# A change to a kernel

A Trainium2 kernel in Tile for eight cores. Each change is traced through the code before it is run; then its result is given, and at the end why.

## The inputs

From the reference program:

~~~python
D_MODEL = 1024
BATCH = 1
SEQ = 256
DEPTH = 2
GRID_W = 64
CTX_LEN = 256
D_FF = 2816
H_RET = 4
RET_DV = D_MODEL // H_RET
RET_DK = RET_DV // 2
RET_CHUNK = 128
H_DIFF = 8
DIFF_DV = D_MODEL // H_DIFF
DIFF_DH = DIFF_DV // 2
Q_BLOCK = 128
ROPE_BASE = 10000.0
RET_DECAY_EXP0 = 5.0
EPS = 1e-6
N_MOD = 9
SPLIT_SIZES = (H_RET * RET_DK, H_RET * RET_DK, H_RET * RET_DV, H_RET * RET_DV,
               H_DIFF * 2 * DIFF_DH, H_DIFF * 2 * DIFF_DH, H_DIFF * DIFF_DV, 2 * D_MODEL)
SPLIT_POINTS = tuple(int(v) for v in np.cumsum(SPLIT_SIZES)[:-1])
IN_WIDTH = int(sum(SPLIT_SIZES))
kernel_name = "hybrid_retention_diffattn_dit_block"
_drawn_inputs = setup_float32
def setup_float32(seed: int = 0) -> dict:
    key = jax.random.key(0)
    ks = jax.random.split(key, 15)
    f32 = jnp.float32
    nrm = lambda k, shape, s: s * jax.random.normal(k, shape, f32)
    decay0 = jnp.log(2.0 ** (RET_DECAY_EXP0 + jnp.arange(H_RET, dtype=f32)) - 1.0)
    return {
        "x": nrm(ks[0], (BATCH, SEQ, D_MODEL), 1.0),
        "c": nrm(ks[1], (BATCH, D_MODEL), 1.0),
        "ctx": nrm(ks[2], (BATCH, CTX_LEN, D_MODEL), 1.0),
        "c_ctx": nrm(ks[3], (D_MODEL,), 1.0),
        "w_ada": nrm(ks[4], (DEPTH, D_MODEL, N_MOD * D_MODEL), D_MODEL ** -0.5),
        "b_ada": nrm(ks[5], (DEPTH, N_MOD * D_MODEL), 0.02),
        "norm_w": 1.0 + nrm(ks[6], (DEPTH, 6, D_MODEL), 0.02),
        "ffn_w_in": nrm(ks[7], (DEPTH, 2, D_MODEL, 2 * D_FF), D_MODEL ** -0.5),
        "ffn_w_out": nrm(ks[8], (DEPTH, 2, D_FF, D_MODEL), D_FF ** -0.5),
        "w_in": nrm(ks[9], (DEPTH, D_MODEL, IN_WIDTH), D_MODEL ** -0.5),
        "w_out": nrm(ks[10], (DEPTH, D_MODEL, D_MODEL), D_MODEL ** -0.5),
        "ret_decay_logit": decay0[None, None, :] + nrm(ks[11], (DEPTH, 2, H_RET), 0.1),
        "ret_gn_w": 1.0 + nrm(ks[12], (DEPTH, H_RET * RET_DV), 0.02),
        "diff_lambda": nrm(ks[13], (DEPTH, 4, DIFF_DH), 0.1),
        "diff_subln_w": 1.0 + nrm(ks[14], (DEPTH, DIFF_DV), 0.02),
    }
def setup_float32(seed=0):
    import zlib
    import numpy as np
    out = dict(_drawn_inputs(seed))
    spreads = {}
    factors = {'ret_gn_w': 5.383, 'diff_lambda': 3.055, 'diff_subln_w': 4.861}
    for name, (base, spread) in spreads.items():
        noise = np.random.default_rng([zlib.crc32(name.encode()), seed]).standard_normal(out[name].shape)
        drawn = base * np.exp(spread * noise) if base else spread * noise
        out[name] = jnp.asarray(drawn.astype(out[name].dtype))
    for name, factor in factors.items():
        out[name] = (out[name] * factor).astype(out[name].dtype)
    return out
def setup_inputs():
    return {k: jnp.asarray(v).astype(jnp.bfloat16) for k, v in setup_float32(0).items()}
~~~

## The kernel

This version passes the check below. Parts that the changes do not touch are left out, as marked.

~~~python
import math
import numpy as np
import ml_dtypes
import concourse.bass as bass
from concourse import mybir
from concourse.kernels.custom_comms import mesh
BF = mybir.dt.bfloat16
F32 = mybir.dt.float32
I32 = mybir.dt.int32
ACT = mybir.ActivationFunctionType
OP = mybir.AluOpType
# ... lines 12 to 17 stand in the diff
DFF = 2816
FT = ((0, 128), (128, 128), (256, 96))
AX8 = ("core_a", "core_b", "hbm")
def input_shard_spec():
    return {
        "x": (None, AX8, None),
        "ctx": (None, AX8, None),
        "c": (None, AX8),
        "c_ctx": (AX8,),
        "w_ada": (None, AX8, None),
# ... lines 28 to 30 left out
NTAB = 512 + 1024
def _const_table():
    tab = np.zeros((128, NTAB), np.float64)
    t = np.arange(256)
    p = np.arange(128)
    ang = t[None, :] * (10000.0 ** (-(p % 64) / 64.0))[:, None]
    sgn = np.where(p < 64, 1.0, -1.0)[:, None]
    tab[:, 0:256] = np.cos(ang)
    tab[:, 256:512] = np.sin(ang) * sgn
    rc = (p // 32) % 2
    pos = np.where(rc[:, None] == 0, t[None, :] // 64, t[None, :] % 64)
    ang = pos * (10000.0 ** (-(p % 16) / 16.0))[:, None]
    tab[:, 512:768] = np.cos(ang) * 0.125
    tab[:, 768:1024] = np.cos(ang)
    tab[:, 1024:1280] = np.sin(ang) * 0.125
# ... lines 46 to 105 stand in the diff
            n = (9216 - lo) // 1024
            for i in range(n):
                a = lo + i * 1024
                load(t[:, a:a + 1024], ins["w_ada"][l][:, a:a + 1024])
            adas[l] = t
        def load_ffn_in(l, i):
            t = wp.tile([128, 8, 704], BF, tag=f"fi{(2 * l + i) % 3}", name=f"fi{l}{i}")
            src = ins["ffn_w_in"][l, i].rearrange("(k p) c -> p k c", p=128)
            for k in range(0, 8, 4):
                for h in range(2):
                    load(t[:, k:k + 4, h * 352:(h + 1) * 352],
                         src[:, k:k + 4, bass.ds(pid * 352 + h * DFF, 352)])
            wins[l, i] = t
        def load_ffn_out(l, i):
            t = wp.tile([128, 3, D], BF, tag=f"fo{(2 * l + i) % 3}", name=f"fo{l}{i}")
            src = ins["ffn_w_out"][l, i]
            load(t[:, 0:2, :], src[0:256, :].rearrange("(k p) c -> p k c", p=128))
            load(t[0:96, 2, :], src[256:352, :])
            wouts[l, i] = t
        hd = pid // 2
        odd = pid % 2
        def load_mix(l):
            t = wp.tile([128, 8, 1280], BF, tag="mw", name=f"mw{l}")
            src = ins["w_in"][l].rearrange("(k p) c -> p k c", p=128)
            offs = [hd * 128, hd * 128 + 512, pid * 128 + 3072, pid * 128 + 4096,
                    pid * 128 + 1024, None, pid * 128 + 5120, pid * 128 + 2048,
# ... lines 132 to 138 stand in the diff
            mixo[l] = o
        load_ffn_in(0, 0)
        load_ffn_out(0, 0)
        load_ada(0)
        dl = cp.tile([128, 2, 2], BF, name="dl")
        lamv = cp.tile([128, 2, 4, 64], BF, name="lamv")
        wg = cp.tile([128, 2, 2, 128], BF, name="wg")
        for l in range(2):
            load(dl[:, l, :], ins["ret_decay_logit"][l][:, bass.ds(hd, 1)]
                 .rearrange("a b -> b a").partition_broadcast(128))
            load(lamv[:, l, :, :], ins["diff_lambda"][l].unsqueeze(0).partition_broadcast(128))
            load(wg[:, l, 0, :], ins["ret_gn_w"][l:l + 1, bass.ds(pid * 128, 128)].partition_broadcast(128))
            load(wg[:, l, 1, :], ins["diff_subln_w"][l:l + 1, :].partition_broadcast(128))
        load(tab[:], tabd[:, :])
        load_mix(0)
        depth[0] = 2
        load_ffn_in(0, 1)
        load_ffn_out(0, 1)
        load_ada(1)
        load_ffn_in(1, 0)
        load_ffn_out(1, 0)
        load_mix(1)
        load_ffn_in(1, 1)
        load_ffn_out(1, 1)
# ... lines 163 to 173 stand in the diff
        S.activation(th0[:], ct_sb[:], ACT.Tanh, scale=0.5)
        sc = cp.tile([128, 2], F32, name="sc")
        V.scalar_tensor_tensor(sc[:], th0[:], 1.0, ct_sb[:], op0=OP.add, op1=OP.mult)
# ... lines 177 to 205 stand in the diff
            m = mod[l]
            V.scalar_tensor_tensor(tmp[:], m[:, (3 * b + 1) * 8:(3 * b + 2) * 8, :], 1.0,
# ... lines 208 to 220 stand in the diff
                Gt = ap.tile([128, 8, 32], BF, tag=f"coG{s}", name="co")
                S.copy(Gt[:], tmp[:, :, s].unsqueeze(2).broadcast_to([128, 8, 32]))
                coef["G", l, b, s] = Gt
# ... lines 224 to 235 stand in the diff
            for it in range(2):
                a = sp.tile(shape, F32, tag="nw_a" + tag, name="nw_a")
                V.tensor_mul(a[:], y[:], y[:])
                V.scalar_tensor_tensor(a[:], a[:], -0.5, m, op0=OP.mult, op1=OP.mult)
                if it == 0:
                    y2 = sp.tile(shape, F32, tag="nw_y" + tag, name="nw_y2")
                    V.scalar_tensor_tensor(y2[:], a[:], 1.5, y[:], op0=OP.add, op1=OP.mult)
                    y = y2
# ... lines 244 to 284 stand in the diff
                        PE.matmul(ps[:, c2, :], lhsT=wt(i, c), rhs=rhs(i),
                                  start=(i == 0), stop=(i == len(kt) - 1))
# ... lines 287 to 317 stand in the diff
                              start=(k == 0), stop=(k == 7))
            return ps
        def mix(l, s, hT, full):
            isx = s == 0
            w = mixw[l]
# ... lines 323 to 332 stand in the diff
                    S.copy(raw[:], ps[:])
                    t1 = mp.tile([128, 2, 256], BF, tag="t1", name="t1")
                    t2 = mp.tile([128, 2, 256], BF, tag="t2", name="t2")
                    if nm == "r":
                        V.tensor_mul(t1[:], raw[:], cosr.unsqueeze(1).broadcast_to([128, 2, 256]))
# ... lines 338 to 344 stand in the diff
                    V.tensor_add(o[:], t1[:], t2[:])
                elif nm == "d" and full:
                    S.mul(o[:, 0, :], ps[:, 0, :], 0.125)
                    S.copy(o[:, 1, :], ps[:, 1, :])
                else:
# ... lines 350 to 373 stand in the diff
            krT, kdT = qk["r"][:, n - 1, :], qk["d"][:, n - 1, :]
            kv[s] = (krT, kdT, vt)
            if not full:
                return None
            qrT, qdT = qk["r"][:, 0, :], qk["d"][:, 0, :]
            srcs = [kv[1] + (mcx[l],), kv[0] + (mxx[l],)] if isx else [kv[1] + (mxx[l],)]
# ... lines 380 to 449 stand in the diff
            V.tensor_copy(mT[:], pT[:])
# ... lines 451 to 453 left out
        def setup_mix():
            dlf = cp.tile([128, 4], F32, name="dlf")
            V.tensor_copy(dlf[:], dl[:].rearrange("p l d -> p (l d)"))
            dab = cp.tile([128, 4], F32, name="dab")
            V.tensor_scalar(dab[:], dlf[:], -1.0, None, op0=OP.mult)
            V.tensor_tensor(dab[:], dab[:], dlf[:], op=OP.max)
# ... lines 460 to 466 left out
            lsum = cp.tile([128, 4], F32, name="lsum")
            V.tensor_reduce(lsum[:], lprod[:].rearrange("p l a d -> p (l a) d"), axis=AX.X, op=OP.add)
            S.activation(lsum[:], lsum[:], ACT.Exp)
            nlam = cp.tile([128, 2], F32, name="nlam")
# ... lines 471 to 473 left out
            for l in range(2):
                V.tensor_scalar(nlam[:, l:l + 1], nlam[:, l:l + 1], -lam_init[l], None, op0=OP.add)
            wgs = cp.tile([128, 2, 2, 128], BF, name="wgs")
# ... lines 477 to 484 stand in the diff
            mxx, mcx, mk = {}, {}, {}
            for l in range(2):
                mxx[l] = cp.tile([128, 2, 256], BF, name=f"mxx{l}")
                mcx[l] = cp.tile([128, 2, 256], BF, name=f"mcx{l}")
            for i, (dst, sgn, off, cmp) in enumerate(((mxx, 1.0, 0.0, OP.is_ge), (mxx, -1.0, 0.0, OP.is_le),
                                                      (mcx, 1.0, 256.0, None), (mcx, -1.0, 256.0, None))):
                dd = qp.tile([128, 2, 256], F32, tag=f"src{i % 2}", name="dd")
                V.tensor_scalar(dd[:], dist[:], sgn, off, op0=OP.mult, op1=OP.max if cmp else OP.add)
                if cmp:
                    mk = mp.tile([128, 2, 256], BF, tag="raw", name="mk")
                    V.tensor_scalar(mk[:], dist[:], 0.0, None, op0=cmp)
                for l in range(2):
# ... lines 497 to 500 left out
                    if i % 2:
                        V.tensor_add(dst[l][:], dst[l][:], e[:])
            P_.update(lg=lg, nlam=nlam, wgs=wgs, mxx=mxx, mcx=mcx)
        ada(0, 0, 16, adaA)
        coef_ab(0, 0)
        hs = {s: pre(0, 0, s) for s in (1, 0)}
        for l in range(2):
            last = l == 1
            ys = {}
            ys[1] = ffn(l, 0, 1, hs[1])
            if l == 0:
                ada(0, 16, 72, adas[0])
                coef_g(0, 0)
                coef_ab(0, 1)
            ys[0] = ffn(l, 0, 0, hs[0])
            post(l, 0, 1, ys[1])
            hs[1] = pre(l, 1, 1)
            if l == 0:
                setup_mix()
                coef_g(0, 1)
                coef_ab(0, 2)
                coef_g(0, 2)
            post(l, 0, 0, ys[0])
            hs[0] = pre(l, 1, 0)
            ys[1] = mix(l, 1, hs[1], not last)
            ys[0] = mix(l, 0, hs[0], True)
            if l == 0:
                ada(1, 0, 72, adas[1])
            if not last:
                post(l, 1, 1, ys[1])
# ... lines 531 to 533 left out
            if not last:
                ys[1] = ffn(l, 1, 1, hs[1])
            ys[0] = ffn(l, 1, 0, hs[0])
            if l == 0:
                coef_ab(1, 0)
                coef_g(1, 0)
                coef_ab(1, 1)
                coef_g(1, 1, (0,))
                coef_ab(1, 2, (0,))
                coef_g(1, 2, (0,))
            if not last:
                post(l, 2, 1, ys[1])
                hs[1] = pre(l + 1, 0, 1)
            post(l, 2, 0, ys[0])
            if not last:
# ... lines 549 to 561 stand in the diff
~~~

## The check

Each version is built for the chip and then run in the instruction-level simulator with its race detector on. The run must end, and the outputs must be finite and agree with the reference within bounds. A version can fail by a data race, a semaphore race, a deadlock, NaN or inf, wrong values, a read of memory that it has not written, or a refusal by the build. The simulator fills memory that was never written with NaN and refuses most reads of bytes that still belong to an earlier tile. Tile gives a tile its slot at its first write; tiles of one tag take their slots in the order in which the code first writes them, while other ready work may be reordered; a deadlock over slots is found when the kernel is built.

## Change 1, to the kernel above

~~~diff
--- before.py
+++ after.py
@@ -12,6 +12,8 @@
 AX = mybir.AxisListType
 G8 = [list(range(8))]
 EPS = 1e-6
+RC2, RCA, RCB = 0.37551552, -3.3344152, 4.9974213
+MAGIC = float(0x5F3759DF)
 D = 1024
 NCT = 8
 T = 256
@@ -46,60 +48,207 @@
     tab[:, 1280:1536] = np.sin(ang)
     return tab.astype(ml_dtypes.bfloat16)
 def _ident_table():
-    tab = np.zeros((128, 384), np.float64)
+    tab = np.zeros((128, 576), np.float64)
     tab[:, 0:128] = np.eye(128)
-    tab[:, 128:256] = 1.0
+    tab[:, 128:256] = 1.0 / D
+    tab[:, 512:576] = 1.0
+    hi = float(np.float64(EPS).astype(ml_dtypes.bfloat16))
+    tab[0, 384:512], tab[1, 384:512] = hi, EPS - hi
     for m in range(128):
         first = (m // 16) % 2 == 0
         tab[m + 16 if first else m - 16, 256 + m] = -1.0 if first else 1.0
     return tab.astype(ml_dtypes.bfloat16)
+class _Eng:
+    def __init__(self, rec, real, name):
+        self._r, self._e, self._n = rec, real, name
+    def __getattr__(self, m):
+        f = getattr(self._e, m)
+        return lambda *a, **k: self._r.add(self._n, f, m, a, k)
+def _is_ap(x):
+    return hasattr(x, "tensor") and hasattr(x, "shape")
+def _n(x):
+    return int(np.prod(list(x.shape)[1:])) if len(x.shape) > 1 else 1
+def _psum(x):
+    return x.space == bass.MemoryType.PSUM
+class _Rec:
+    LAT = {"PE": 200, "DVE": 150, "ACT": 155, "POOL": 0, "SP": 0, "GP": 200}
+    def __init__(self):
+        self.ops, self.hist, self.slots, self.first = [], {}, {}, {}
+    def tile(self, pool, bufs, shape, dt, tag=None, name=None):
+        t = pool.tile(shape, dt, tag=tag or name, name=name)
+        key = (id(pool), tag or name)
+        seq = self.slots.setdefault(key, [])
+        nm = t[:].tensor.name
+        if len(seq) >= bufs:
+            self.first[nm] = seq[-bufs]
+        seq.append(nm)
+        return t
+    def add(self, eng, f, m, args, kw, reads=None, writes=None, dur=None, done=None, dma=0):
+        if reads is None:
+            out = kw.get("out", args[0] if args else None)
+            writes = [out] + ([kw["accum_out"]] if kw.get("accum_out") is not None else [])
+            rest = list(args[(0 if "out" in kw else 1):]) + [v for k, v in kw.items() if k not in ("out", "accum_out")]
+            reads = [a for a in rest if _is_ap(a)]
+        if dur is None:
+            dur = self.cost(eng, m, writes[0], reads, kw)
+        i = len(self.ops)
+        deps = set()
+        for a in reads:
+            deps.update(j for j, w in self.hist.get(a.tensor.name, ()) if w)
+        for a in writes:
+            nm = a.tensor.name
+            h = self.hist.get(nm)
+            if h is None and nm in self.first:
+                deps.update(j for j, _ in self.hist.get(self.first[nm], ()))
+            deps.update(j for j, _ in (h or ()))
+        for a, w in [(a, False) for a in reads] + [(a, True) for a in writes]:
+            self.hist.setdefault(a.tensor.name, []).append((i, w))
+        self.ops.append(dict(e=eng, f=f, m=m, a=args, k=kw, d=dur, done=done if done is not None else dur, deps=deps, dma=dma))
+        return i
+    @staticmethod
+    def cost(eng, m, out, reads, kw):
+        n = _n(out)
+        if eng == "PE":
+            n = _n(kw["rhs"]) if "rhs" in kw else int(reads[0].shape[0])
+            return max(n, 32) / 1.95
+        n = max([n] + [_n(r) for r in reads])
+        if eng == "ACT":
+            return 51 + n / 1.2 + (0 if _psum(reads[0]) else 43) + (60 if kw.get("accum_out") is not None else 0)
+        if eng == "DVE":
+            sb = not any(_psum(r) for r in reads if _n(r) > 1) and not _psum(out)
+            two = sb and all(mybir.dt.size(r.dtype) == 2 for r in reads + [out] if _n(r) > 1)
+            if m in ("tensor_mul", "tensor_add", "tensor_sub", "tensor_tensor"):
+                n = n / 2 if two else n
+            elif m in ("tensor_scalar", "tensor_copy"):
+                n = n / 4 if two else (n / 2 if sb else n)
+            elif m == "reciprocal":
+                n = 8 * n
+            return 69 + n / 0.96
+        return 300
+    def emit(self):
+        ops = self.ops
+        n = len(ops)
+        succ = [[] for _ in range(n)]
+        for i, o in enumerate(ops):
+            for j in o["deps"]:
+                succ[j].append(i)
+        bl = [0.0] * n
+        for i in range(n - 1, -1, -1):
+            o = ops[i]
+            t = o["done"] + self.LAT[o["e"]]
+            bl[i] = max([t] + [bl[j] + t for j in succ[i]])
+        left = [len(o["deps"]) for o in ops]
+        fin = [0.0] * n
+        free = dict.fromkeys(self.LAT, 0.0)
+        dma = 0.0
+        sp_next = [i for i, o in enumerate(ops) if o["e"] == "SP"]
+        spp = 0
+        ready = {i for i in range(n) if left[i] == 0}
+        order = []
+        while ready:
+            best, bk = None, None
+            cand = []
+            for i in ready:
+                o = ops[i]
+                if o["e"] == "SP" and i != sp_next[spp]:
+                    continue
+                est = free[o["e"]]
+                for j in o["deps"]:
+                    p = ops[j]
+                    same = p["e"] == o["e"]
+                    lat = 0 if same and o["e"] == "PE" else self.LAT[p["e"]]
+                    if p["done"] == p["d"] and same and o["e"] in ("POOL", "SP"):
+                        lat = 0
+                    est = max(est, fin[j] + lat)
+                cand.append((est, i))
+            m = min(c[0] for c in cand)
+            est, i = max((c for c in cand if c[0] <= m + 30), key=lambda c: bl[c[1]])
+            o = ops[i]
+            if o["dma"]:
+                st = max(est + (400 if o["e"] == "POOL" else 1300), dma)
+                dma = st + o["dma"]
+                fin[i] = max(est + o["done"], dma + 700)
+                free[o["e"]] = est + o["d"]
+            else:
+                fin[i] = est + o["done"]
+                free[o["e"]] = est + o["d"]
+            if o["e"] == "SP":
+                spp += 1
+            o["t"] = est
+            order.append(i)
+            ready.discard(i)
+            for j in succ[i]:
+                left[j] -= 1
+                if left[j] == 0:
+                    ready.add(j)
+        assert len(order) == n
+        order.sort(key=lambda i: ops[i]["t"])
+        for i in order:
+            o = ops[i]
+            o["f"](*o["a"], **o["k"])
+        return max(fin)
 def kernel(tc, ins, outs):
     nc = tc.nc
     pid = nc.sync.partition_id()
-    V, S, PE, SP = nc.vector, nc.scalar, nc.tensor, nc.sync
+    R = _Rec()
+    V, S, PE = _Eng(R, nc.vector, "DVE"), _Eng(R, nc.scalar, "ACT"), _Eng(R, nc.tensor, "PE")
+    GP = _Eng(R, nc.gpsimd, "POOL")
     import contextlib
     with contextlib.ExitStack() as es:
-        wp = es.enter_context(tc.tile_pool(name="wp", bufs=1))
-        cp = es.enter_context(tc.tile_pool(name="cp", bufs=1))
-        ap = es.enter_context(tc.tile_pool(name="ap", bufs=2))
-        qp = es.enter_context(tc.tile_pool(name="qp", bufs=1))
-        mp = es.enter_context(tc.tile_pool(name="mp", bufs=2))
-        sp = es.enter_context(tc.tile_pool(name="sp", bufs=3))
-        psA = es.enter_context(tc.tile_pool(name="psA", bufs=3, space=bass.MemoryType.PSUM))
-        psY = es.enter_context(tc.tile_pool(name="psY", bufs=2, space=bass.MemoryType.PSUM))
-        psB = es.enter_context(tc.tile_pool(name="psB", bufs=2, space=bass.MemoryType.PSUM))
-        psS = es.enter_context(tc.tile_pool(name="psS", bufs=1, space=bass.MemoryType.PSUM))
-        def psum(pool, shape, dt=F32, tag="p"):
-            return pool.tile(shape, dt, tag=tag, name=tag)
+        BUFS = {"wp": 1, "cp": 1, "ap": 2, "qp": 1, "mp": 2, "sp": 2}
+        pools = {n: es.enter_context(tc.tile_pool(name=n, bufs=b)) for n, b in BUFS.items()}
+        PB = {0: 3, 1: 3, "S": 1, "M": 1}
+        pps = {n: es.enter_context(tc.tile_pool(name=f"ps{n}", bufs=b, space=bass.MemoryType.PSUM))
+               for n, b in PB.items()}
+        class _Pool:
+            def __init__(self, n):
+                self.n = n
+            def tile(self, shape, dt, tag=None, name=None):
+                return R.tile(pools[self.n], BUFS[self.n], shape, dt, tag=tag, name=name)
+        wp, cp, ap, qp, mp, sp = (_Pool(n) for n in ("wp", "cp", "ap", "qp", "mp", "sp"))
+        def psum(p, shape, dt=F32):
+            return R.tile(pps[p], PB[p], shape, dt, tag="p", name="p")
+        def nbytes(x):
+            return int(np.prod(list(x.shape))) * mybir.dt.size(x.dtype)
         idd = nc.inline_tensor(_ident_table(), name="identtab")
         tabd = nc.inline_tensor(_const_table(), name="consttab")
-        idt = cp.tile([128, 384], BF, name="idt")
+        idt = cp.tile([128, 576], BF, name="idt")
         tab = cp.tile([128, NTAB], BF, name="tab")
         xin = cp.tile([32, 2, D], BF, name="xin")
         cin = cp.tile([2, 128], BF, name="cin")
         adaA = wp.tile([128, 2048], BF, name="adaA")
         rows = cp.tile([96, 3, 128], BF, name="rows")
-        S.dma_start(out=adaA[:, 0:1024], in_=ins["w_ada"][0][:, 0:1024])
-        S.dma_start(out=cin[0:1, :], in_=ins["c"][:, :])
-        S.dma_start(out=cin[1:2, :], in_=ins["c_ctx"][:].unsqueeze(0))
-        S.dma_start(out=idt[:], in_=idd[:, :])
-        S.dma_start(out=adaA[:, 1024:2048], in_=ins["w_ada"][0][:, 1024:2048])
-        S.dma_start(out=xin[:, 1, :], in_=ins["ctx"][0])
-        S.dma_start(out=xin[:, 0, :], in_=ins["x"][0])
-        S.dma_start(out=rows[:, 0, :], in_=ins["norm_w"].rearrange("l n (c p) -> (l n c) p", p=128))
+        def early(out, in_):
+            R.add("SP", lambda: nc.scalar.dma_start(out=out, in_=in_), "dma", (), {}, reads=[], writes=[out],
+                  dur=60, done=1900, dma=max(100, nbytes(out) / 330))
+        early(adaA[:, 0:1024], ins["w_ada"][0][:, 0:1024])
+        early(cin[0:1, :], ins["c"][:, :])
+        early(cin[1:2, :], ins["c_ctx"][:].unsqueeze(0))
+        early(idt[:], idd[:, :])
+        early(adaA[:, 1024:2048], ins["w_ada"][0][:, 1024:2048])
+        early(xin[:, 1, :], ins["ctx"][0])
+        early(xin[:, 0, :], ins["x"][0])
+        early(rows[:, 0, :], ins["norm_w"].rearrange("l n (c p) -> (l n c) p", p=128))
         for l in range(2):
-            S.dma_start(out=rows[0:72, 1 + l, :], in_=ins["b_ada"][l].rearrange("(j p) -> j p", p=128))
-        ident, ones, rotm = idt[:, 0:128], idt[:, 128:256], idt[:, 256:384]
+            early(rows[0:72, 1 + l, :], ins["b_ada"][l].rearrange("(j p) -> j p", p=128))
+        ident, onesd, rotm = idt[:, 0:128], idt[:, 128:256], idt[:, 256:384]
+        epsr, one2 = idt[0:2, 384:512], idt[0:2, 512:544]
         adas, wins, wouts, mixw, mixo = {}, {}, {}, {}, {}
-        chain = []
+        chain, loads = [], []
         depth = [4]
-        def load(out, in_):
-            d = SP.dma_start(out=out, in_=in_)
-            if len(chain) >= depth[0]:
-                tc.add_manual_dep(d.ins, chain[-depth[0]].ins.name,
-                                  mybir.DependencyInfo(mybir.DependencyClass.Sync, mybir.DependencyReason.DATA),
-                                  reason="pace")
-            chain.append(d)
+        def load(out, in_, eff=1.0):
+            d = depth[0]
+            def go():
+                i = nc.sync.dma_start(out=out, in_=in_)
+                if len(chain) >= d:
+                    tc.add_manual_dep(i.ins, chain[-d].ins.name,
+                                      mybir.DependencyInfo(mybir.DependencyClass.Sync, mybir.DependencyReason.DATA),
+                                      reason="pace")
+                chain.append(i)
+            k = R.add("SP", go, "dma", (), {}, reads=[], writes=[out], dur=60, done=1900, dma=max(100, eff * nbytes(out) / 330))
+            if len(loads) >= d:
+                R.ops[k]["deps"].add(loads[-d])
+            loads.append(k)
         def load_ada(l):
             t = wp.tile([128, 9216], BF, tag="ada", name=f"ada{l}")
             lo = 2048 if l == 0 else 0
@@ -132,7 +281,7 @@
                     pid * 128 + 6144, pid * 128 + 7168]
             offs[5] = hd * 256 + (1 - odd) * 128 + 1024
             for j in [0, 1, 2, 3, 4, 5, 6, 7, 8, 9]:
-                load(t[:, :, j * 128:(j + 1) * 128], src[:, :, bass.ds(offs[j], 128)])
+                load(t[:, :, j * 128:(j + 1) * 128], src[:, :, bass.ds(offs[j], 128)], 2.0)
             mixw[l] = t
             o = wp.tile([128, D], BF, name=f"mo{l}")
             load(o[:], ins["w_out"][l])
@@ -163,11 +312,11 @@
         cosr, sinr = tab[:, 0:256], tab[:, 256:512]
         cosd = tab[:, 512:1024].rearrange("p (n t) -> p n t", n=2)
         sind = tab[:, 1024:1536].rearrange("p (n t) -> p n t", n=2)
-        def tr(pool, in_, pp, ff):
-            t = psum(pool, [ff, pp], BF)
+        def tr(in_, pp, ff):
+            t = psum("M", [ff, pp], BF)
             PE.transpose(t[:], in_, ident[0:pp, 0:pp])
             return t
-        cT = tr(psB, cin[:], 2, 128)
+        cT = tr(cin[:], 2, 128)
         ct_sb = cp.tile([128, 2], F32, name="ct_sb")
         V.tensor_copy(ct_sb[:], cT[:])
         th0 = cp.tile([128, 2], F32, name="th0")
@@ -177,29 +326,35 @@
         scb = cp.tile([128, 2], BF, name="scb")
         V.tensor_scalar(scb[:], sc[:], 0.5, None, op0=OP.mult)
         nwT = cp.tile([128, 2, 6, 8], F32, name="nwT")
-        pt = tr(psB, rows[0:96, 0, :], 96, 128)
+        pt = tr(rows[0:96, 0, :], 96, 128)
         V.tensor_copy(nwT[:].rearrange("p l n c -> p (l n c)"), pt[:])
         baT = cp.tile([128, 2, 72], F32, name="baT")
         for l in range(2):
-            pt = tr(psB, rows[0:72, 1 + l, :], 72, 128)
+            pt = tr(rows[0:72, 1 + l, :], 72, 128)
             V.tensor_copy(baT[:, l, :], pt[:])
         mod = {}
         for l in range(2):
             mod[l] = cp.tile([128, 72, 2], F32, name=f"mod{l}")
         def ada(l, lo, hi, wt):
             n = hi - lo
-            ps = psum(psS, [128, n, 2], tag="s")
+            ps = psum("M", [128, n, 2])
             for j in range(n):
                 PE.matmul(ps[:, j, :], lhsT=wt[:, (lo + j) * 128:(lo + j + 1) * 128], rhs=scb[:],
                           start=True, stop=True)
             part = qp.tile([128, n, 2], F32, tag="adp", name="adp")
             S.copy(part[:], ps[:])
             allp = qp.tile([128, 8, n, 2], F32, tag="adall", name="adall")
-            mesh.tile_mesh_einops_device(tc, allp[:], part[:], repeat="R p j s -> S p R j s",
-                                         replica_groups=G8, stream="a")
+            gather(allp[:], part[:], "R p j s -> S p R j s", "a")
             V.tensor_reduce(mod[l][:, lo:hi, :], allp[:].rearrange("p r j s -> p j s r"), axis=AX.X, op=OP.add)
             V.tensor_tensor(mod[l][:, lo:hi, :], mod[l][:, lo:hi, :],
                             baT[:, l, lo:hi].unsqueeze(2).broadcast_to([128, n, 2]), op=OP.add)
+        def gather(dst, src, pat, stream):
+            R.add("POOL", lambda: mesh.tile_mesh_einops_device(tc, dst, src, repeat=pat, replica_groups=G8, stream=stream),
+                  "ag", (), {}, reads=[src], writes=[dst], dur=120, done=2400, dma=max(300, nbytes(dst) / 360))
+        def scatter(dst, src, stream):
+            R.add("POOL", lambda: mesh.tile_mesh_einops_device(tc, dst, src, reduce="R p S f -> S p f", op=OP.add,
+                                                               replica_groups=G8, stream=stream),
+                  "rs", (), {}, reads=[src], writes=[dst], dur=800, done=4500, dma=nbytes(src) / 180)
         coef = {}
         def coef_ab(l, b, streams=(0, 1)):
             tmp = sp.tile([128, 8, 2], F32, tag="ctmp", name="ctmp")
@@ -208,13 +363,13 @@
                                    nwT[:, l, 2 * b, :].unsqueeze(2).broadcast_to([128, 8, 2]), op0=OP.add, op1=OP.mult)
             for s in streams:
                 A = ap.tile([128, 8, 32], BF, tag=f"coA{s}", name="co")
-                S.copy(A[:], tmp[:, :, s].unsqueeze(2).broadcast_to([128, 8, 32]))
+                S.mul(A[:], tmp[:, :, s].unsqueeze(2).broadcast_to([128, 8, 32]), RC2)
                 B = ap.tile([128, 8, 32], BF, tag=f"coB{s}", name="co")
                 S.copy(B[:], m[:, 24 * b:24 * b + 8, s].unsqueeze(2).broadcast_to([128, 8, 32]))
                 coef["A", l, b, s], coef["B", l, b, s] = A, B
         def coef_g(l, b, streams=(0, 1)):
             tmp = sp.tile([128, 8, 2], F32, tag="ctmp", name="ctmp")
-            V.scalar_tensor_tensor(tmp[:], mod[l][:, (3 * b + 2) * 8:(3 * b + 3) * 8, :], (1.0 if b == 1 else 0.5),
+            V.scalar_tensor_tensor(tmp[:], mod[l][:, (3 * b + 2) * 8:(3 * b + 3) * 8, :], (RC2 if b == 1 else 0.5 * RC2),
                                    nwT[:, l, 2 * b + 1, :].unsqueeze(2).broadcast_to([128, 8, 2]),
                                    op0=OP.mult, op1=OP.mult)
             for s in streams:
@@ -224,12 +379,11 @@
         xres = {}
         for s in (1, 0):
             xt = cp.tile([128, 8, 32], F32, name=f"xr{s}")
-            pt = psum(psB, [128, 8, 32], BF)
+            pt = psum(s, [128, 8, 32], BF)
             for c in range(8):
                 PE.transpose(pt[:, c, :], xin[:, s, c * 128:(c + 1) * 128], ident[0:32, 0:32])
             V.tensor_copy(xt[:], pt[:])
             xres[s] = xt
-        MAGIC = float(0x5F3759DF)
         def newton(out, m, shape, tag):
             y = sp.tile(shape, F32, tag="nw_y" + tag, name="nw_y")
             V.tensor_scalar(y[:].bitcast(I32), m.bitcast(I32), -0.5, MAGIC, op0=OP.mult, op1=OP.add)
@@ -244,41 +398,47 @@
                 else:
                     V.scalar_tensor_tensor(out, a[:], 1.5, y[:], op0=OP.add, op1=OP.mult)
         def rstd_of(src, s):
-            sq = sp.tile([128, 8, 32], BF, tag="sq", name="sq")
+            sq = sp.tile([128, 8, 32], BF, tag=f"sq{s}", name="sq")
             S.activation(sq[:], src, ACT.Square)
-            st = psum(psS, [128, 32], tag="s")
+            v = psum("S", [128, 32])
+            PE.matmul(v[:], lhsT=epsr, rhs=one2, start=True, stop=False)
             for c in range(8):
-                PE.matmul(st[:], lhsT=ones, rhs=sq[:, c, :], start=(c == 0), stop=(c == 7))
-            m = sp.tile([128, 32], F32, tag="ms", name="ms")
-            V.tensor_scalar(m[:], st[:], 1.0 / D, EPS, op0=OP.mult, op1=OP.add)
-            r = sp.tile([128, 32], BF, tag="rs", name="rs")
-            newton(r[:], m[:], [128, 32], "t")
+                PE.matmul(v[:], lhsT=onesd, rhs=sq[:, c, :], start=False, stop=(c == 7))
+            y0 = sp.tile([128, 32], F32, tag=f"ny{s}", name="ny")
+            V.tensor_scalar(y0[:].bitcast(I32), v[:].bitcast(I32), -0.5, MAGIC, op0=OP.mult, op1=OP.add)
+            a = sp.tile([128, 32], F32, tag=f"na{s}", name="na")
+            V.tensor_mul(a[:], y0[:], y0[:])
+            w = sp.tile([128, 32], F32, tag=f"nw{s}", name="nw")
+            V.tensor_mul(w[:], a[:], v[:])
+            p = sp.tile([128, 32], F32, tag=f"np{s}", name="np")
+            V.scalar_tensor_tensor(p[:], w[:], RCA, w[:], op0=OP.add, op1=OP.mult)
+            r = sp.tile([128, 32], BF, tag=f"nr{s}", name="nr")
+            V.scalar_tensor_tensor(r[:], p[:], RCB, y0[:], op0=OP.add, op1=OP.mult)
             return r[:].unsqueeze(1).broadcast_to([128, 8, 32])
         def post(l, b, s, y):
-            z = sp.tile([128, 8, 32], BF, tag="z", name="z")
+            z = sp.tile([128, 8, 32], BF, tag=f"z{s}", name="z")
             V.tensor_mul(z[:], y, coef["G", l, b, s][:])
             r = rstd_of(y, s)
-            u = sp.tile([128, 8, 32], BF, tag="u", name="u")
+            u = sp.tile([128, 8, 32], BF, tag=f"u{s}", name="u")
             V.tensor_mul(u[:], z[:], r)
             xt = xres[s]
             V.tensor_add(xt[:], xt[:], u[:])
         def pre(l, b, s):
             xt = xres[s]
             r = rstd_of(xt[:], s)
-            xa = sp.tile([128, 8, 32], BF, tag="xa", name="xa")
+            xa = sp.tile([128, 8, 32], BF, tag=f"xa{s}", name="xa")
             V.tensor_mul(xa[:], xt[:], coef["A", l, b, s][:])
-            h1 = sp.tile([128, 8, 32], BF, tag="h1", name="h1")
+            h1 = sp.tile([128, 8, 32], BF, tag=f"h1{s}", name="h1")
             V.tensor_mul(h1[:], xa[:], r)
-            h = sp.tile([128, 8, 32], BF, tag="h", name="h")
+            h = sp.tile([128, 8, 32], BF, tag=f"h{s}", name="h")
             V.tensor_add(h[:], h1[:], coef["B", l, b, s][:])
             hT = qp.tile([128, 8, 8, 32], BF, tag=f"hT{s}", name="hT")
-            mesh.tile_mesh_einops_device(tc, hT[:], h[:], repeat="R p c t -> S p R c t",
-                                         replica_groups=G8, stream=f"s{s}")
+            gather(hT[:], h[:], "R p c t -> S p R c t", f"s{s}")
             return hT
         def out_proj(s, kt, wt, rhs, scale):
             src = qp.tile([128, 8, 8, 32], BF, tag=f"src{s}", name="src")
             for cc in range(4):
-                ps = psum(psY, [128, 2, 256], tag="y")
+                ps = psum(s, [128, 2, 256])
                 for c2 in range(2):
                     c = cc * 2 + c2
                     for i, (k, kn) in enumerate(kt):
@@ -287,31 +447,28 @@
                 S.mul(src[:, :, cc * 2:cc * 2 + 2, :].rearrange("p r c t -> p c r t"),
                       ps[:].rearrange("p c (r t) -> p c r t", t=32), scale)
             y = ap.tile([128, 8, 32], BF, tag=f"y{s}", name="y")
-            mesh.tile_mesh_einops_device(tc, y[:].rearrange("p c t -> p (c t)"),
-                                         src[:].rearrange("p r c t -> p r (c t)"),
-                                         reduce="R p S f -> S p f", op=OP.add,
-                                         replica_groups=G8, stream=f"s{s}")
+            scatter(y[:].rearrange("p c t -> p (c t)"), src[:].rearrange("p r c t -> p r (c t)"), f"s{s}")
             return y[:]
         def ffn(l, i, s, hT):
             w, wo = wins[l, i], wouts[l, i]
             hid = ap.tile([128, 3, 256], BF, tag=f"hid{s}", name="hid")
             for j, (f0, fn) in enumerate(FT):
-                ps = psum(psA, [128, 2, 256])
+                ps = psum(s, [128, 2, 256])
                 for half in range(2):
                     for k in range(8):
                         PE.matmul(ps[0:fn, half, :], lhsT=w[:, k, half * 352 + f0:half * 352 + f0 + fn],
                                   rhs=hT[:, :, k, :], start=(k == 0), stop=(k == 7))
-                th = sp.tile([128, 256], BF, tag="th", name="th")
+                th = sp.tile([128, 256], BF, tag=f"th{s}", name="th")
                 S.activation(th[0:fn, :], ps[0:fn, 0, :], ACT.Tanh, scale=0.5)
-                u = sp.tile([128, 256], BF, tag="hu", name="hu")
+                u = sp.tile([128, 256], BF, tag=f"hu{s}", name="hu")
                 V.scalar_tensor_tensor(u[0:fn, :], th[0:fn, :], 1.0, ps[0:fn, 0, :], op0=OP.add, op1=OP.mult)
                 V.tensor_mul(hid[0:fn, j, :], u[0:fn, :], ps[0:fn, 1, :])
             return out_proj(s, FT, lambda i2, c: wo[0:FT[i2][1], i2, c * 128:(c + 1) * 128],
                             lambda i2: hid[0:FT[i2][1], i2, :], 0.5)
         kv = {}
-        def proj_fm(l, hT, cols):
+        def proj_fm(l, s, hT, cols):
             w = mixw[l]
-            ps = psum(psA, [128, len(cols), 256])
+            ps = psum(s, [128, len(cols), 256])
             for n, c in enumerate(cols):
                 for k in range(8):
                     PE.matmul(ps[:, n, :], lhsT=w[:, k, c * 128:(c + 1) * 128], rhs=hT[:, :, k, :],
@@ -323,10 +480,10 @@
             nlam, wgs, mxx, mcx = (P_[q] for q in ("nlam", "wgs", "mxx", "mcx")) if full else (None, None, None, None)
             n = 2 if full else 1
             qk = {}
-            hC = qp.tile([128, 8, 256], BF, tag="hC", name="hC")
+            hC = qp.tile([128, 8, 256], BF, tag=f"hC{s}", name="hC")
             V.tensor_copy(hC[:].rearrange("p c (r t) -> p c r t", t=32), hT[:].rearrange("p r c t -> p c r t"))
             for nm, cols in (("r", (0, 1)), ("d", (2, 3))):
-                ps = proj_fm(l, hT, cols if full else cols[1:])
+                ps = proj_fm(l, s, hT, cols if full else cols[1:])
                 o = qp.tile([128, n, 256], BF, tag=f"qk{nm}{s}", name="qk")
                 if isx:
                     raw = mp.tile([128, 2, 256], BF, tag="raw", name="raw")
@@ -338,7 +495,7 @@
                         V.tensor_mul(t2[0:64], raw[64:128], sinr[64:128].unsqueeze(1).broadcast_to([64, 2, 256]))
                         V.tensor_mul(t2[64:128], raw[0:64], sinr[0:64].unsqueeze(1).broadcast_to([64, 2, 256]))
                     else:
-                        pr = psum(psB, [128, 2, 256])
+                        pr = psum(s, [128, 2, 256])
                         PE.matmul(pr[:], lhsT=rotm, rhs=raw[:], start=True, stop=True)
                         V.tensor_mul(t1[:], raw[:], cosd)
                         V.tensor_mul(t2[:], pr[:], sind)
@@ -350,24 +507,24 @@
                     S.copy(o[:], ps[:])
                 qk[nm] = o
             vt = qp.tile([128, 2, 384], BF, tag=f"v{s}", name="vt")
-            U = mp.tile([128, 2, 2, 128], BF, tag="U", name="U") if full else None
+            U = mp.tile([128, 2, 2, 128], BF, tag=f"U{s}", name="U") if full else None
             for t in range(2):
-                ps = psum(psA, [128, 384])
+                ps = psum(s, [128, 384])
                 for k in range(8):
                     PE.matmul(ps[:], lhsT=hC[:, k, t * 128:(t + 1) * 128], rhs=w[:, k, 512:896],
                               start=(k == 0), stop=(k == 7))
                 S.copy(vt[:, t, :], ps[:])
                 if not full:
                     continue
-                pg = psum(psA, [128, 384])
+                pg = psum(s, [128, 384])
                 for k in range(8):
                     PE.matmul(pg[:], lhsT=hC[:, k, t * 128:(t + 1) * 128], rhs=w[:, k, 896:1280],
                               start=(k == 0), stop=(k == 7))
-                th = mp.tile([128, 384], BF, tag="gth", name="gth")
+                th = mp.tile([128, 384], BF, tag=f"gth{s}", name="gth")
                 S.activation(th[:], pg[:], ACT.Tanh, scale=0.5)
-                u1 = mp.tile([128, 128], BF, tag="gu", name="gu")
+                u1 = mp.tile([128, 128], BF, tag=f"gu{s}", name="gu")
                 V.scalar_tensor_tensor(u1[:], th[:, 0:128], 1.0, pg[:, 0:128], op0=OP.add, op1=OP.mult)
-                u2 = mp.tile([128, 128], BF, tag="gu2", name="gu2")
+                u2 = mp.tile([128, 128], BF, tag=f"gu2{s}", name="gu2")
                 V.scalar_tensor_tensor(u2[:], th[:, 128:256], 1.0, u1[:], op0=OP.add, op1=OP.mult)
                 V.tensor_mul(U[:, t, 0, :], u2[:], wgs[:, l, 0, :])
                 V.scalar_tensor_tensor(U[:, t, 1, :], th[:, 256:384], 1.0, wgs[:, l, 1, :], op0=OP.add, op1=OP.mult)
@@ -380,70 +537,70 @@
             ns = len(srcs)
             ST = qp.tile([128, 2 * ns, 256], BF, tag=f"ST{s}", name="ST")
             for g, (kr, _, _, M) in enumerate(srcs):
-                ps = psum(psB, [128, 2, 256])
+                ps = psum(s, [128, 2, 256])
                 for st in range(2):
                     PE.matmul(ps[:, st, :], lhsT=kr[:, st * 128:(st + 1) * 128], rhs=qrT, start=True, stop=True)
                 V.tensor_mul(ST[:, 2 * g:2 * g + 2, :], ps[:], M[:])
-            py = psum(psB, [128, 2, 256])
+            py = psum(s, [128, 2, 256])
             for t in range(2):
                 for st in range(2 * ns):
                     PE.matmul(py[:, t, :], lhsT=ST[:, st, t * 128:(t + 1) * 128],
                               rhs=srcs[st // 2][2][:, st % 2, 0:256], start=(st == 0), stop=(st == 2 * ns - 1))
-            ms = sp.tile([128, 4], F32, tag="mms", name="mms")
-            mv = sp.tile([128, 2, 2], F32, tag="mv", name="mv")
-            ysb = mp.tile([128, 2, 128], F32, tag="ysb", name="ysb")
+            ms = sp.tile([128, 4], F32, tag=f"mms{s}", name="mms")
+            mv = sp.tile([128, 2, 2], F32, tag=f"mv{s}", name="mv")
+            ysb = mp.tile([128, 2, 128], F32, tag=f"ysb{s}", name="ysb")
             for t in range(2):
-                bs = sp.tile([128, 6], F32, tag="bs", name="bs")
+                bs = sp.tile([128, 6], F32, tag=f"bs{s}", name="bs")
                 V.bn_stats(bs[:], py[:, t, :])
                 V.bn_aggr(mv[:, t, :], bs[:])
             S.copy(ysb[:], py[:, :, 0:128])
             V.tensor_scalar(ms[:, 0:2], mv[:, :, 1], EPS, None, op0=OP.add)
-            po = psum(psB, [128, 2, 128], tag="p")
-            Z = sp.tile([128, 4], F32, tag="Z", name="Z")
-            P = {}
+            po = psum("M", [128, 2, 128])
+            P, Z = {}, {}
             for t in range(2):
+                Z[t] = sp.tile([128, 2], F32, tag=f"Z{t}{s}", name="Z")
                 for c in range(2):
-                    ps = psum(psA, [128, ns * 256])
+                    ps = psum(s, [128, ns * 256])
                     for g in range(ns):
                         PE.matmul(ps[:, g * 256:(g + 1) * 256], lhsT=qdT[64 * c:64 * c + 64, t * 128:(t + 1) * 128],
                                   rhs=srcs[g][1][64 * c:64 * c + 64, :],
                                   start=True, stop=True)
-                    nm = sp.tile([128, 1], F32, tag="nm", name="nm")
+                    nm = sp.tile([128, 1], F32, tag=f"nm{s}", name="nm")
                     V.reduce_max(nm[:], ps[:], axis=AX.X, negate=True)
-                    p = qp.tile([128, ns * 256], BF, tag=f"P{t}{c}", name="P")
-                    S.activation(p[:], ps[:], ACT.Exp, bias=nm[:], accum_out=Z[:, 2 * t + c:2 * t + c + 1])
+                    p = qp.tile([128, ns * 256], BF, tag=f"P{t}{c}{s}", name="P")
+                    S.activation(p[:], ps[:], ACT.Exp, bias=nm[:], accum_out=Z[t][:, c:c + 1])
                     P[t, c] = p
             for t in range(2):
-                rz = sp.tile([128, 2], F32, tag="rz", name="rz")
-                V.reciprocal(rz[:], Z[:, 2 * t:2 * t + 2])
+                rz = sp.tile([128, 2], F32, tag=f"rz{s}", name="rz")
+                V.reciprocal(rz[:], Z[t][:])
                 V.tensor_mul(rz[:, 1:2], rz[:, 1:2], nlam[:, l:l + 1])
-                Dg = mp.tile([128, 2, 128], BF, tag="Dg", name="Dg")
+                Dg = mp.tile([128, 2, 128], BF, tag=f"Dg{s}", name="Dg")
                 for c in range(2):
                     V.tensor_scalar(Dg[:, c, :], ident, rz[:, c:c + 1], None, op0=OP.mult)
-                pa = psum(psY, [128, 2 * ns, 128], tag="y")
+                pa = psum(s, [128, 2 * ns, 128])
                 for st in range(2 * ns):
                     for c in range(2):
                         PE.matmul(pa[:, st, :], lhsT=P[t, c][:, st * 128:(st + 1) * 128], rhs=Dg[:, c, :],
                                   start=(c == 0), stop=(c == 1))
-                at = mp.tile([128, 2 * ns, 128], BF, tag="at", name="at")
+                at = mp.tile([128, 2 * ns, 128], BF, tag=f"at{s}", name="at")
                 V.tensor_copy(at[:], pa[:])
                 for st in range(2 * ns):
                     PE.matmul(po[:, t, :], lhsT=at[:, st, :], rhs=srcs[st // 2][2][:, st % 2, 256:384],
                               start=(st == 0), stop=(st == 2 * ns - 1))
-            msd = sp.tile([128, 2], F32, tag="msd", name="msd")
+            msd = sp.tile([128, 2], F32, tag=f"msd{s}", name="msd")
             for t in range(2):
-                junk = mp.tile([128, 128], BF, tag="junk", name="junk")
+                junk = mp.tile([128, 128], BF, tag=f"junk{s}", name="junk")
                 S.activation(junk[:], po[:, t, :], ACT.Square, scale=128.0 ** -0.5, accum_out=msd[:, t:t + 1])
             V.tensor_scalar(ms[:, 2:4], msd[:], EPS, None, op0=OP.add)
-            rn = sp.tile([128, 4], F32, tag="rn", name="rn")
-            newton(rn[:], ms[:], [128, 4], "m")
+            rn = sp.tile([128, 4], F32, tag=f"rn{s}", name="rn")
+            newton(rn[:], ms[:], [128, 4], f"m{s}")
             mT = qp.tile([128, 256], BF, tag=f"mT{s}", name="mT")
-            pT = psum(psB, [128, 256], BF)
+            pT = psum(s, [128, 256], BF)
             for t in range(2):
-                yn = mp.tile([128, 128], BF, tag="yn", name="yn")
+                yn = mp.tile([128, 128], BF, tag=f"yn{s}", name="yn")
                 V.tensor_scalar(yn[:], ysb[:, t, :], mv[:, t, 0:1], rn[:, t:t + 1], op0=OP.subtract, op1=OP.mult)
                 V.tensor_mul(yn[:], yn[:], U[:, t, 0, :])
-                m2 = mp.tile([128, 128], BF, tag="m2", name="m2")
+                m2 = mp.tile([128, 128], BF, tag=f"m2{s}", name="m2")
                 V.scalar_tensor_tensor(m2[:], po[:, t, :], rn[:, 2 + t:3 + t], U[:, t, 1, :], op0=OP.mult, op1=OP.mult)
                 V.tensor_add(m2[:], m2[:], yn[:])
                 PE.transpose(pT[:, t * 128:(t + 1) * 128], m2[:], ident)
@@ -477,8 +634,8 @@
             for l in range(2):
                 V.tensor_scalar(wgs[:, l, 0, :], wg[:, l, 0, :], 0.25, None, op0=OP.mult)
                 V.tensor_scalar(wgs[:, l, 1, :], wg[:, l, 1, :], 0.5 * (1.0 - lam_init[l]), None, op0=OP.mult)
-            dist = qp.tile([128, 2, 256], F32, tag="hC", name="dist")
-            nc.gpsimd.iota(dist[:], pattern=[[-128, 2], [1, 256]], base=0, channel_multiplier=-1,
+            dist = qp.tile([128, 2, 256], F32, tag="hC0", name="dist")
+            GP.iota(dist[:], pattern=[[-128, 2], [1, 256]], base=0, channel_multiplier=-1,
                            allow_small_or_imprecise_dtypes=True)
             lnk = cp.tile([128, 1], F32, name="lnk")
             V.memset(lnk[:], -0.5 * math.log(128.0))
@@ -549,13 +706,16 @@
                 hs[0] = pre(l + 1, 0, 0)
         xb = cp.tile([128, 8, 32], BF, name="xb")
         V.tensor_copy(xb[:], xres[0][:])
-        pt = psum(psB, [32, 8, 128], BF)
+        pt = psum(0, [32, 8, 128], BF)
         for c in range(8):
             PE.transpose(pt[:, c, :], xb[:, c, :], ident)
         xo = cp.tile([32, D], BF, name="xo")
         S.copy(xo[:], pt[:].rearrange("t c f -> t (c f)"))
         fin = wp.tile([32, 8, D], BF, tag="ada", name="fin")
-        mesh.tile_mesh_einops_device(tc, fin[:], xo[:], repeat="R p f -> S p R f", replica_groups=G8, stream="s0")
+        gather(fin[:], xo[:], "R p f -> S p R f", "s0")
+        with tc.manual_schedule():
+            est = R.emit()
+        print("model", est)
         ov = outs[0][0].rearrange("(r p) f -> p r f", p=32)
-        SP.dma_start(out=ov[:, 0:4, :], in_=fin[:, 0:4, :])
-        S.dma_start(out=ov[:, 4:8, :], in_=fin[:, 4:8, :])
+        nc.sync.dma_start(out=ov[:, 0:4, :], in_=fin[:, 0:4, :])
+        nc.scalar.dma_start(out=ov[:, 4:8, :], in_=fin[:, 4:8, :])
~~~

### Trace

1. The hunks, in order.
 - Constants `RC2`, `RCA`, `RCB` and a module-level `MAGIC`.
 - The identity table widens to 576 columns: 1/D, split EPS rows and ones.
 - `_Eng` and `_Rec` record calls. `emit()` list-schedules them and replays them sorted by modelled time, inside `tc.manual_schedule()`.
 - Pools: `sp` drops from 3 to 2 buffers. PSUM pools become `{0: 3, 1: 3, "S": 1, "M": 1}`.
 - `early` and `load` record DMAs; mesh calls go through `gather` and `scatter`.
 - The coefficients are scaled by RC2, and `rstd_of` becomes one polynomial step.
 - Many tags gain a stream suffix, `Z` splits per `t`, `dist` takes tag `hC0`, and the tail calls `R.emit()`.

2. Table and rstd. Is `epsr` written? `tab[0, 384:512], tab[1, 384:512] = hi, EPS - hi` writes it, and `one2` is `idt[0:2, 512:544]`, set by `tab[:, 512:576] = 1.0`. Operands are [2,128] and [2,32], giving [128,32]. The first matmul has `start=True` and the eight later ones have `start=False`, so one accumulation group fills one bank. The Trainium skill on PSUM says the first matmul clears the bits and later ones add, so this matches.

3. Polynomial. With w = y0²·v = 1: 1 − 3.3344 + 4.9974 = 2.6630, and times 0.37551552 that is 1.0000. RC2 is folded into A by `S.mul(..., RC2)` and into G by `RC2` or `0.5 * RC2`. The B term carries no rstd and is not scaled. `V.tensor_mul(w[:], a[:], v[:])` has one PSUM input, which VectorE allows. The values agree.

4. PSUM capacity: 3 + 3 + 1 + 1 = 8 banks. The largest tiles are [128,2,256] and [128,512] in F32, 2 KiB each. `ada` with n = 72 takes 72·2·4 = 576 bytes. `po` in "M" is [128,2,128], 1 KiB. No other "M" tile is created between `po` and its last read in `mix`, and all of `mix(l, 1)` is recorded before `mix(l, 0)`. Eight banks suffice.

5. SBUF growth: `P` gains 4 KiB, `hC` 4 KiB, and the `mp` pairs (U, ysb, at, Dg, gth and the rest) roughly 10 KiB. The `wp` tiles are near 98 KiB and the others well below 100 KiB, so no tight total appears. Newton's `nw_y` needs two slots at once (y and y2), and two exist.

6. Recorder slot rule. `self.first[nm] = seq[-bufs]` names the old tile, and the first write runs `deps.update(j for j, _ in self.hist.get(self.first[nm], ()))`. Only accesses of the old tile recorded so far become dependencies. Question: is there a tile whose old occupant is read by code recorded later?

7. Tag `ada`, one buffer. `load_ada(1)` is recorded before `ada(0, 16, 72, adas[0])`, so the PE reads of ada0 are not dependencies of the ada1 load. In the replay the SP queue would stop at that load until PE finishes. The queue behind it holds only later weight loads, and the readers of ada0 need only earlier ones. A wait, not a cycle. The `fi`, `fo` and `mw` reuses have the same shape: each later load waits for compute that needs only loads ahead of it.

8. Tag `coA0` in `ap`, two buffers. Creation order for stream 0: (0,0), (0,1), (0,2), (1,0), (1,1), (1,2). The sixth takes the place of the fourth, (1,0). At l = 0 the code runs `coef_ab(1, 0)`, then `coef_ab(1, 1)`, then `coef_ab(1, 2, (0,))`; `hs[0] = pre(l + 1, 0, 0)`, the reader of A(1,0), comes after. When the write of A(1,2) is recorded, the history of A(1,0) holds only its own write, so no edge to the reader exists. `coB0` is the same.

9. Tag `coG0`, same order. G(1,1) replaces G(0,2), read by `post(l, 2, 0, ys[0])` recorded later. G(1,2) replaces G(1,0), read by post(1,0,0) in the next layer. G(0,2) replaces G(0,0), read by post(0,0,0), recorded after `coef_g(0, 2)`. Several first writes therefore lack the edge.

10. Did the earlier code stand this? There Tile could let other ready work pass a write waiting for a slot. Here the replay is inside `tc.manual_schedule()`, after `order.sort(key=lambda i: ops[i]["t"])`. The name and that sort indicate that the emitted order is kept; its body is not printed.

11. Where does `emit` place G(1,2)? Its dependencies are mod[1], nwT, a `ctmp` slot and the write of G(1,0). mod[1] comes from `ada(1, 0, 72, adas[1])`, recorded right after the mixes of layer 0; its "M" bank frees when `po` of stream 0 has been read. The gather adds about 2.4 us or more. Choice is greedy: only candidates within 30 ns of the earliest compete on `bl`, so a low-priority copy runs as soon as ACT idles, and ACT idles during each 2.4 us gather and 4.5 us scatter. ffn(0,1) alone needs 48 matmuls of 256/1.95 = 131 ns plus 24 in out_proj per stream, so about 9.4 us each, then scatter, post and pre. ffn(1,0) on stream 0 comes still later.

12. Cycle. ACT reaches the copy into G(1,2) before the ACT work of ffn(1,0,0) (`S.activation(th...)`, `S.mul(src...)`). Slots of `coG0` are then held by G(1,0) and G(1,1), or by an even older tile. G(1,0) is released after `V.tensor_mul(z[:], y, coef["G", l, b, s][:])` in post(1,0,0), which needs y, which needs that `S.mul` on ACT. With the emitted order kept inside `tc.manual_schedule()`, the later `S.mul` on ScalarE cannot pass. A(1,2) likewise waits on pre(1,0,0), which needs out_proj of ffn(0,1) on ACT.

13. Remaining places. `dist` under `hC0` is recorded before hC of stream 0, with all its reads. `fin` under `ada` follows ada1's reads in record order. The stream tags keep first writes and reads in record order.

14. Weighing. Numerics, banks and space hold. The missing edges for coefficient tiles recorded ahead of the old tile's reader form a slot cycle when emission order is kept and ACT reaches the copy before the ACT work that the old tile's reader needs, with several chances per run. Doubt remains over what `manual_schedule` permits. The forecast is a deadlock over slots, found at build.

Verdict before the run: it deadlocks (chance of passing: 22 in 100).

### Result

The version was refused by the build.

~~~text
ValueError: Not enough space for pool "mp" with 27 kb per partition, max_allocated=0 in MemoryType.SB. There was 26.75 kb per partition left
Pool allocated at kernel.py:230
~~~

## Trying a fix

The numbers belong to pool "mp": it wants 27 kb and finds 26.75 after wp, cp, ap and qp. Its tags recount to 13.5 kb: raw, t1, t2 take 3; suffixed U, ysb 2 each; gth and the at pair 1.5 each; Dg 1; gu, gu2, junk, yn, m2 0.5 each. Two buffers make 27. The suffixes, such as `tag=f"U{s}"`, added 10 kb, against step 5. "sp" comes after mp and wants about 19.75 kb at two buffers, so the real shortage is near 20 kb. The repair here cuts both pools. One buffer per stream tag keeps the streams apart; only `nw_y` holds two live tiles, so y2 needs its own tag. Fewer slots also lean on the recorder, whose incomplete slot edges steps 8 and 9 found; those are completed before `emit` orders the operations.

~~~diff
--- before.py
+++ after.py
@@ -128,4 +128,7 @@
     def emit(self):
         ops = self.ops
+        for nm, old in self.first.items():
+            if nm in self.hist:
+                ops[self.hist[nm][0][0]]["deps"].update(j for j, _ in self.hist.get(old, ()))
         n = len(ops)
         succ = [[] for _ in range(n)]
@@ -196,5 +199,5 @@
     import contextlib
     with contextlib.ExitStack() as es:
-        BUFS = {"wp": 1, "cp": 1, "ap": 2, "qp": 1, "mp": 2, "sp": 2}
+        BUFS = {"wp": 1, "cp": 1, "ap": 2, "qp": 1, "mp": 1, "sp": 1}
         pools = {n: es.enter_context(tc.tile_pool(name=n, bufs=b)) for n, b in BUFS.items()}
         PB = {0: 3, 1: 3, "S": 1, "M": 1}
@@ -393,5 +396,5 @@
                 V.scalar_tensor_tensor(a[:], a[:], -0.5, m, op0=OP.mult, op1=OP.mult)
                 if it == 0:
-                    y2 = sp.tile(shape, F32, tag="nw_y" + tag, name="nw_y2")
+                    y2 = sp.tile(shape, F32, tag="nw_z" + tag, name="nw_y2")
                     V.scalar_tensor_tensor(y2[:], a[:], 1.5, y[:], op0=OP.add, op1=OP.mult)
                     y = y2
~~~

At one buffer mp takes 13.5 kb and sp about 10, together near 23.5 of the 26.75 kb left. Every printed tile of these tags is read out before the next first write, apart from the retagged y2. The completed edges should place G(1,2) and A(1,2) after the readers of G(1,0) and A(1,0). Remaining risks are a left-out tile in setup_mix that shares a tag with a live one, and some ordering rule of `manual_schedule` that is not printed. Chance of passing: 70 in 100.

The patched version passed the check.

The pass confirms that the cuts to `mp` and `sp` fit and that the replay with completed edges builds and agrees with the reference; it was not run on a chip. The patch cures the fault. It gives up the second buffer in both pools, and with it overlap within a stream. No run tested the slot edges alone, so their need is not proven. "against step 5" fits only that step's conclusion: it had itself put the growth of `mp` at roughly 10 KiB.

## Why change 1 failed

The rule that decides the case: the tags × bytes × buffers of all SBUF pools open at the same time must fit together in the partition, which the Trainium skill's SBUF page puts at roughly 208 KiB usable.

Before the change the streams shared their tags in `mp`, and the same list came to 8704 × 2 bytes, or 17 KiB. Ahead of `mp` stand `wp` (97 KiB), `ap` (14), `qp` (about 46) and `cp` (about 24, partly left out).

On a chip. The build refuses this version, so no program exists and nothing reaches a chip.

The trace in hindsight. Step 5 went wrong at "the others well below 100 KiB, so no tight total appears". No sum was formed. The printed shapes give about 130 KiB beside `wp`, and with its 97 that passes 208 by about 20. `P` gains 2 KiB and not 4, since stream 1's tiles are 512 bytes each. Step 14's "space hold" rested on this.

The slot cycle of steps 8 to 12 was not run: the refusal named space only. The missing edge is real in the recorder, since `deps.update(j for j, _ in self.hist.get(self.first[nm], ()))` sees only accesses already recorded. The patched version adds the later ones at the start of `emit`, so the first write of G(1,2) is placed after `post(1,0,0)` has read G(1,0). Whether the build would have found a deadlock without them stays open.

To carry over. When a change splits shared pool tags by stream, add up bytes × tags × buffers for every SBUF pool open at the same time against the usable 208 KiB per partition, including pools allocated after the one that grew.
